# A change to a kernel

A Trainium2 kernel in raw Bass. Each change is traced through the code before it is run; then its result is given, and at the end why.

## The inputs

From the reference program:

~~~python
D_MODEL = 1024
BATCH = 1
SEQ = 256
DEPTH = 2
HEAD_DIM = 64
ROPE_THETA = 10000.0
NORM_EPS = 1e-6
GMLP_GROUPS = 4
GMLP_WIDTH = GMLP_GROUPS * HEAD_DIM
GMLP_CHUNK = 128
DIL_CONFIGS = ((128, 1), (512, 4), (2048, 16))
DIL_HEADS_PER_GROUP = 4
DIL_HEADS = DIL_HEADS_PER_GROUP * len(DIL_CONFIGS)
DIL_WIDTH = DIL_HEADS * HEAD_DIM
DIL_OUT_WIDTH = DIL_HEADS_PER_GROUP * HEAD_DIM
EVEN_IN = 2 * GMLP_WIDTH + 3 * DIL_WIDTH
EVEN_OUT = GMLP_WIDTH + DIL_OUT_WIDTH
MOBA_HEADS = 12
MOBA_WIDTH = MOBA_HEADS * HEAD_DIM
MOBA_BLOCK = 256
MOBA_TOPK = 3
MOBA_Q_CHUNK = 16
CONV_WIDTH = 256
CONV_TAPS = 3
ODD_IN = 3 * MOBA_WIDTH + 3 * CONV_WIDTH
ODD_OUT = MOBA_WIDTH + CONV_WIDTH
D_FF = 2816
N_EXPERTS = 8
TOP_K = 2
D_FF_EXPERT = 3584
N_EVEN = (DEPTH + 1) // 2
N_ODD = DEPTH // 2
kernel_name = "hybrid_gmlp_dilated_moba_shortconv_moe"
_drawn_inputs = setup_inputs
def setup_inputs(seed: int = 0) -> dict:
    key = jax.random.key(seed)
    ks = jax.random.split(key, 22)
    def nrm(k, shape, scale):
        return jax.random.normal(k, shape, jnp.float32) * scale
    def gain(k, shape):
        return 1.0 + 0.02 * jax.random.normal(k, shape, jnp.float32)
    ne, no = N_EVEN, N_ODD
    return {
        'x': nrm(ks[0], (BATCH, SEQ, D_MODEL), 1.0),
        'norm_mix': gain(ks[1], (DEPTH, D_MODEL)),
        'norm_ffn': gain(ks[2], (DEPTH, D_MODEL)),
        'w_in_ab': nrm(ks[3], (ne, D_MODEL, EVEN_IN), D_MODEL ** -0.5),
        'gmlp_v_gain': gain(ks[4], (ne, GMLP_WIDTH)),
        'gmlp_ws': nrm(ks[5], (ne, GMLP_GROUPS, GMLP_CHUNK, GMLP_CHUNK), GMLP_CHUNK ** -0.5),
        'gmlp_bs': 1.0 + 0.1 * jax.random.normal(ks[6], (ne, GMLP_GROUPS, GMLP_CHUNK), jnp.float32),
        'dil_q_gain': gain(ks[7], (ne, HEAD_DIM)),
        'dil_k_gain': gain(ks[8], (ne, HEAD_DIM)),
        'w_out_ab': nrm(ks[9], (ne, EVEN_OUT, D_MODEL), EVEN_OUT ** -0.5),
        'ffn_w_gate': nrm(ks[10], (ne, D_MODEL, D_FF), D_MODEL ** -0.5),
        'ffn_w_up': nrm(ks[11], (ne, D_MODEL, D_FF), D_MODEL ** -0.5),
        'ffn_w_down': nrm(ks[12], (ne, D_FF, D_MODEL), D_FF ** -0.5),
        'w_in_cd': nrm(ks[13], (no, D_MODEL, ODD_IN), D_MODEL ** -0.5),
        'moba_q_gain': gain(ks[14], (no, HEAD_DIM)),
        'moba_k_gain': gain(ks[15], (no, HEAD_DIM)),
        'conv_w': nrm(ks[16], (no, CONV_TAPS, CONV_WIDTH), CONV_TAPS ** -0.5),
        'w_out_cd': nrm(ks[17], (no, ODD_OUT, D_MODEL), ODD_OUT ** -0.5),
        'router_w': nrm(ks[18], (no, D_MODEL, N_EXPERTS), D_MODEL ** -0.5),
        'moe_w_gate': nrm(ks[19], (no, N_EXPERTS, D_MODEL, D_FF_EXPERT), D_MODEL ** -0.5),
        'moe_w_up': nrm(ks[20], (no, N_EXPERTS, D_MODEL, D_FF_EXPERT), D_MODEL ** -0.5),
        'moe_w_down': nrm(ks[21], (no, N_EXPERTS, D_FF_EXPERT, D_MODEL), D_FF_EXPERT ** -0.5),
    }
def setup_inputs(seed=0):
    import zlib
    import numpy as np
    out = dict(_drawn_inputs(seed))
    spreads = {}
    factors = {'gmlp_v_gain': 3.596,
     'dil_q_gain': 3.278,
     'dil_k_gain': 4.932,
     'moba_q_gain': 8.0,
     'moba_k_gain': 8.0}
    for name, (base, spread) in spreads.items():
        noise = np.random.default_rng([zlib.crc32(name.encode()), seed]).standard_normal(out[name].shape)
        drawn = base * np.exp(spread * noise) if base else spread * noise
        out[name] = __import__('jax').numpy.asarray(drawn.astype(out[name].dtype))
    for name, factor in factors.items():
        out[name] = (out[name] * factor).astype(out[name].dtype)
    return out
~~~

## The kernel

This version passes the check below. Parts that the changes do not touch are left out, as marked.

~~~python
from contextlib import ExitStack
import numpy as np
import concourse.bass as bass
from concourse import mybir
F32 = mybir.dt.float32
F32R = mybir.dt.float32r
BF16 = mybir.dt.bfloat16
I32 = mybir.dt.int32
ACT = mybir.ActivationFunctionType
ALU = mybir.AluOpType
AX = mybir.AxisListType
P = 128
SEQ, D = 256, 1024
TT = SEQ // P
KD = D // P
HD = 64
# ... lines 17 to 19 left out
HEADS = 12
QW = HEADS * HD
CW = 256
FF = 2816
FE = 3584
NE = 8
# ... lines 26 to 28 left out
RING = 7
TILE = 4096
UNIT = 1024
SPLITS = 4
AHEAD = 2
SLAB = 512
PHASE, FFN_PHASE = 32, -64
SLABS = FE // SLAB
JOB_TILES = 3 * SLABS
JOB_UNITS = JOB_TILES * TILE // UNIT
JOBS_MAX = NE + 3
JCOLS = JOBS_MAX + 1
C_ID, C_IOTA, C_UP, C_ONE = 0, 128, 256, 384
# ... lines 42 to 48 stand in the diff
R_MIX, R_FFN, R_BS, R_CONV = 0, 16, 32, 36
R_ROWS = R_CONV + 6
B_DQ, B_DK, B_MQ, B_MK, B_GV = 0, 64, 128, 192, 256
def constant_tables():
# ... lines 53 to 61 left out
    for t in range(TT):
        rows = slice(t * P, t * P + P)
        c[:, C_COS + t * HD:C_COS + (t + 1) * HD] = np.concatenate([cos[rows], cos[rows]], 1)
        c[:, C_SIN + t * HD:C_SIN + (t + 1) * HD] = np.concatenate([-sin[rows], sin[rows]], 1)
    e = np.arange(NE)
    c[:, C_LT:C_LT + 64] = (e[None, :] < e[:, None]).reshape(1, 64)
# ... lines 68 to 73 stand in the diff
        q = (t * P + p)[:, None]
        k = np.arange(keys)[None, :]
        for g, (window, dil) in enumerate(((128, 1), (512, 4), (2048, 16))):
# ... lines 77 to 121 left out
def decoder_trunk(nc, x, norm_mix, norm_ffn, w_in_ab, gmlp_v_gain, gmlp_ws, gmlp_bs, dil_q_gain, dil_k_gain,
# ... lines 123 to 126 left out
    U_MOE, T_MOE = len(units), len(tiles)
# ... lines 128 to 131 left out
    with ExitStack() as ctx:
        base = (nc.sbuf_base + 31) // 32 * 32
        place = [base]
        def at(name, shape, dt, offset):
            return nc.alloc_sbuf_tensor_at(name, [P, *shape], dt, offset=offset)
        def keep(name, shape, dt=F32):
            size = int(np.prod(shape)) * (2 if dt == BF16 else 4)
            t = at(name, shape, dt, place[0])
            place[0] += (size + 31) // 32 * 32
            return t
        raw = keep("raw_ring", [RING, TILE])
        wh = keep("w_hi", [SPLITS, UNIT], F32R)
        wl = keep("w_lo", [SPLITS, UNIT], F32R)
        xres = keep("x_residual", [TT, D])
        cst = keep("const", [C_COLS])
        colpar = keep("col_params", [48])
# ... lines 148 to 154 stand in the diff
        rope_t = keep("rope_tables", [4, TT, HD])
        rowpar = keep("row_params", [512])
        row_scale = at("row_scale", [2, SEQ], F32, place[0])
        ws_t = keep("gmlp_wT", [GG, P])
# ... lines 159 to 164 left out
        R1 = R0 + 16384
# ... lines 166 to 170 left out
        xs = at("x_scaled", [TT, D], F32, R1)
# ... lines 172 to 202 left out
        xg_hi = at("xg_hi", [KD, P], F32R, R0)
        xg_lo = at("xg_lo", [KD, P], F32R, R0 + 4096)
        msg = at("moe_silu", [2, SLAB], F32, R0 + 8192)
        mh = at("moe_h", [2, SLAB], F32, R0 + 12288)
        mh_lo = at("moe_hT_lo", [2, 4, P], F32R, R1)
        mh_hi = at("moe_hT_hi", [2, 4, P], F32R, R1 + 12288)
# ... lines 209 to 221 stand in the diff
        def sem(name):
            return ctx.enter_context(nc.semaphore(name))
# ... lines 224 to 229 left out
        hi_ready, lo_ready, unit_used = sem("hi_ready"), sem("lo_ready"), sem("unit_used")
# ... lines 231 to 245 left out
        head_ms, head_std, head_rstd = sem("head_ms"), sem("head_std"), sem("head_rstd")
        q_roped, k_roped = sem("q_roped"), sem("k_roped")
# ... lines 248 to 258 stand in the diff
        p_scaled, p_scaled_pool, p_recip = sem("probs_scaled"), sem("probs_scaled_pool"), sem("recip_ready")
        c_p_scaled, c_p_scaled_pool, c_recip = sem("c_probs_scaled"), sem("c_probs_scaled_pool"), sem("c_recip_ready")
# ... lines 261 to 269 left out
        pick_ready, gather_done, xg_hi_ready, xg_lo_ready = (
            sem("pick_ready"), sem("gather_done"), sem("xg_hi_ready"), sem("xg_lo_ready"))
# ... lines 272 to 274 left out
        last_done, last_added = sem("last_done"), sem("last_added")
        last_hi, last_lo = sem("last_hi"), sem("last_lo")
# ... lines 277 to 283 stand in the diff
        MX, NM, LS, RL = 240, 264, 288, 312
        def head_sums(at_, which, t):
# ... lines 286 to 294 stand in the diff
            t, r0, n, c0, w = units[u]
            _, nrow, ncol = tiles[t]
# ... lines 297 to 332 left out
        job_steps = [("g", 0), ("u", 0)]
# ... lines 334 to 352 left out
        def c_rope_part(eng, link, scratch, which, t, h0, n, roped, rooted=True):
# ... lines 354 to 361 left out
            for a, b in ((0, HH), (HH, 0)):
                ins = eng.tensor_tensor(t2[:, :, a:a + HH], v[:, :, b:b + HH],
                                        sin[:, a:a + HH].unsqueeze(1).broadcast_to([P, n, HH]), ALU.mult)
            link(ins)
            if not rooted:
                ins = eng.tensor_tensor(v, t1, t2, ALU.add)
            else:
                link(eng.tensor_tensor(t1, t1, t2, ALU.add))
                rs = head_sums(HRS, which, t)[:, h0:h0 + n]
                ins = eng.tensor_tensor(v, t1, rs.unsqueeze(2).broadcast_to([P, n, HD]), ALU.mult)
# ... lines 372 to 401 left out
        def _(sp):
# ... lines 403 to 406 left out
            def job_loads(e, j, static_first, begin=0, stop=JOB_TILES):
                for i in range(begin, stop):
                    kind, s = job_steps[i]
                    if static_first and i == RING:
                        store_rows()
                    if static_first and i < RING:
                        sp.wait_ge(lo_ready, tile_last[T_MOE - RING + i] + 1)
                    else:
                        sp.wait_ge(lo_ready, j * JOB_UNITS + (U_MOE + (i - RING + 1) * (TILE // UNIT)))
                    if kind == "d":
                        src = moe_w_down[0, e, s * SLAB:(s + 1) * SLAB, :]
                        dst = raw[:, i % RING, :].rearrange("p (k f) -> p k f", k=4)
                    else:
                        w = moe_w_gate if kind == "g" else moe_w_up
                        src = w[0, e, :, s * SLAB:(s + 1) * SLAB]
                        dst = raw[:, i % RING, :].rearrange("p (k f) -> p k f", k=KD)
                    if len(src.shape) == 3:
                        src = src.rearrange("o (k p) f -> p (o k) f", p=P)
                    else:
# ... lines 426 to 433 stand in the diff
            for t, (src, nrow, ncol) in enumerate(tiles):
                if t >= RING:
                    sp.wait_ge(lo_ready, tile_last[t - RING] + 1)
                if t == T_MOE - 1:
                    job_loads(0, 0, True, 0, EARLY)
                    sp.wait_ge(s_done, C_O0 + C_N)
                    sp.wait_ge(pT_done, C_O0 + 8)
                dst = raw[:, t % RING, 0:nrow * ncol].rearrange("p (k f) -> p k f", f=ncol)
                if t == 0:
                    for q in range(4):
                        sp.dma_start(dst[:, 2 * q:2 * q + 2, :], src[:, 2 * q:2 * q + 2, :]).then_inc(
                            quarter_loaded[q] if q < 3 else slot_loaded[0], 16)
                    sp.dma_start(xres[:, 1, :], x[0, P:2 * P, :]).then_inc(x_loaded[1], 16)
                else:
                    sp.dma_start(dst, src).then_inc(slot_loaded[t % RING], 16)
# ... lines 449 to 478 left out
        def _(pool):
# ... lines 480 to 484 left out
            def step(ins):
                n[0] += 1
                ins.then_inc(pool_chain, 1)
                pool.wait_ge(pool_chain, n[0])
# ... lines 489 to 534 left out
            for back in (1, 2):
                for c in range(2):
                    step(pool.tensor_scalar(conv_s[:, 0:SEQ - back], conv_z[:, c, 0:SEQ - back],
                                            taps[2 - back][:, c:c + 1], None, ALU.mult))
                    step(pool.tensor_tensor(conv_y[:, c, back:SEQ], conv_y[:, c, back:SEQ],
                                            conv_s[:, 0:SEQ - back], ALU.add))
            pool.wait_ge(cv_copied, 2)
# ... lines 542 to 559 stand in the diff
                    in_=y[:, :], in_offset=None, bounds_check=SEQ + P - 1, oob_is_err=True,
# ... lines 561 to 570 stand in the diff
            with pool.Fori(1, jobs) as j:
                one = pool.snap(pool.to_reg(j))
                pool.wait_ge(zeroed, 1)
                pool.wait_ge(home_ready, one)
# ... lines 575 to 588 stand in the diff
            def three(out_, sh, sl, mh_, ml_, start, stop):
                pe.matmul(out_, sh, mh_, start=start, stop=False)
                pe.matmul(out_, sh, ml_, start=False, stop=False)
                return pe.matmul(out_, sl, mh_, start=False, stop=stop)
            def setup_mix():
                pe.wait_ge(ident_loaded, 16)
                pe.wait_ge(mix_loaded, 16)
                pe.transpose(ps[:, 5, 0:16], par_rows[0:16, :], cst[0:16, 0:16]).then_inc(setup_pe, 1)
            def setup_columns():
                pe.wait_ge(par_loaded, 48)
                pe.transpose(ps[:, 6, 0:R_ROWS], par_rows[0:R_ROWS, :], cst[0:R_ROWS, 0:R_ROWS]).then_inc(setup_pe, 1)
# ... lines 600 to 1076 left out
            pe.wait_ge(sel_ready, 2)
            pe.matmul(ps[:, 5, 8:16], ones, sel[0], start=True, stop=False)
# ... lines 1079 to 1097 stand in the diff
                    pe.wait_ge(hT_lo, SLABS * j + i)
                for c in range(4):
                    mm = pe.transpose(ps[:, 4, c * P:(c + 1) * P], mh[:, i % 2, c * P:(c + 1) * P], ident)
# ... lines 1101 to 1103 left out
            def job(j, m):
                for v, (kind, i) in enumerate(job_steps):
                    if kind == "g" and i >= 2:
                        pe.wait_ge(silu_ready, SLABS * j + (i - 1))
                    if kind == "u" and i >= 2:
                        pe.wait_ge(h_ready, SLABS * j + (i - 1))
# ... lines 1110 to 1114 left out
                    for q in range(4):
# ... lines 1116 to 1128 left out
                        else:
                            b = (0 if kind == "g" else 2) + i % 2
                            for r in range(2):
                                k = 2 * q + r
                                cs = slice(r * 512, r * 512 + 512)
                                mm = three(bank(b), xg_hi[:, k, :], xg_lo[:, k, :], wh[:, w % SPLITS, cs],
                                           wl[:, w % SPLITS, cs], k == 0, k == KD - 1)
                        mm.then_inc(unit_used, 1)
                        if kind == "d" and i == SLABS - 2 and q == 1:
# ... lines 1138 to 1159 stand in the diff
                for t in range(TT):
                    pe.matmul(bank(QUARTER_BANKS[half * TT + t]), pick_t[:, t, :], y_hi[:, cs], start=True, stop=False)
# ... lines 1162 to 1166 left out
        def _(act):
# ... lines 1168 to 1239 left out
            def evict(u_end, c, m, ncol, layer):
                b = (c % 2) * 2
                act.wait_ge(unit_used, u_end)
                dst = pqk[:, :, m * 512:m * 512 + ncol] if m < 3 else pv[:, :, (m - 3) * 512:(m - 3) * 512 + ncol]
# ... lines 1244 to 1246 left out
            def square(dst, which, r):
                at_ = which * QW + r * 6 * HD
# ... lines 1249 to 1500 left out
            for half in range(2):
                act.wait_ge(xt_done, 15 + half)
                act.activation(raw_t[:, 4 * half:4 * half + 4, P:2 * P], ps[:, 6 + half, :].rearrange("p (k f) -> p k f", k=4),
                               ACT.Copy).then_inc(raw_ready_act, 1)
# ... lines 1505 to 1508 left out
            def first_gathered():
                for k in range(KD):
                    if k % 2 == 0:
                        act.wait_ge((first_pair_done, gather_done)[k // 2 % 2], k // 4 + 1)
                    g = gain_rows[3] + k
                    ins = act.activation(xg_hi[:, k, :], ps[:, PAIR_BANKS[k // 2], (k % 2) * P:(k % 2 + 1) * P], ACT.Copy,
# ... lines 1515 to 1527 stand in the diff
                act.wait_ge(hT_done, SLABS * j + (i + 1))
# ... lines 1529 to 1534 stand in the diff
            for t in range(TT):
                ins = act.activation(rt[:, T_EXP + t:T_EXP + t + 1], rt[:, T_DIFF + t:T_DIFF + t + 1], ACT.Exp,
                                     scale=small[:, RS + t:RS + t + 1])
# ... lines 1538 to 1544 stand in the diff
                    moe_split_hi(act, j, SPLITS - 1)
                for v, (kind, i) in enumerate(job_steps):
                    for w in range(4 * v + SPLITS, min(4 * v + 4 + SPLITS, JOB_UNITS + SPLITS - 1)):
                        if kind == "d" and i == SLABS - 2 and w == 4 * v + SPLITS + 2:
                            turned_h(j, SLABS - 1)
                        moe_split_hi(act, j, w)
                    if kind == "g":
                        act.wait_ge(unit_used, j * JOB_UNITS + (U_MOE + 4 * v + 4))
                        if i >= 2:
                            act.wait_ge(h_ready, SLABS * j + (i - 1))
# ... lines 1555 to 1571 stand in the diff
                    act.wait_ge(unit_used, later * JOB_UNITS + (U_MOE + JOB_UNITS))
                act.activation(y_hi[:, half * 512:(half + 1) * 512], bank(6 + half), ACT.Copy,
                               scale=rt[:, T_GSLOT:T_GSLOT + 1]).then_inc(last_hi, 1)
        @block.vector
        def _(dve):
            chain = [0]
            def link(ins):
                chain[0] += 1
                ins.then_inc(dve_chain, 1)
                dve.wait_ge(dve_chain, chain[0])
            def x_lo(n, t, half):
                dve.wait_ge(xt_hi, 4 * n + 2 * t + half + 1)
                for kk in range(4):
                    k = 4 * half + kk
                    g = gain_rows[n] + k
                    ins = dve.scalar_tensor_tensor(
# ... lines 1588 to 1658 left out
            def head_squares(layer, which, r, src):
                dve.wait_ge(sq_ready, 4 * layer + 2 * which + r + 1)
                at_ = HSS + 8 + which * TT * HEADS
# ... lines 1662 to 1748 left out
            def attention():
# ... lines 1750 to 1771 left out
                def scale(n):
# ... lines 1773 to 1790 left out
                for g in range(GG):
                    ins = dve.scalar_tensor_tensor(
# ... lines 1793 to 1895 left out
            def residual(n, t):
# ... lines 1897 to 1900 left out
                for half in range(2):
                    v = xres[:, t, half * 512:(half + 1) * 512]
                    if n == 0:
                        ins = dve.tensor_tensor(v, v, bank(2 * t + half), ALU.add)
                    else:
                        ins = dve.scalar_tensor_tensor(out=v, in0=bank(4 + 2 * t + half), scalar=small[:, RS + t:RS + t + 1],
# ... lines 1907 to 1990 left out
            def r(c, n=1):
                return rt[:, c:c + n]
            def r2(c):
                return rt[:, c:c + TT * NE]
# ... lines 1995 to 2009 left out
            def positions(t):
# ... lines 2011 to 2014 left out
                dve.tensor_scalar(pick[:, t, :], cst[:, C_IOTA:C_IOTA + P], r(T_JP + t * JCOLS), None,
                                  ALU.is_equal).then_inc((first_pick, pick_ready)[t], 1)
            dve.wait_ge(zeroed, 1)
# ... lines 2018 to 2024 left out
            link(ins)
# ... lines 2026 to 2053 stand in the diff
            def first_gathered():
                for k in range(KD):
# ... lines 2056 to 2058 left out
                    ins = dve.scalar_tensor_tensor(
                        out=xg_lo[:, k, :], in0=ps[:, PAIR_BANKS[k // 2], (k % 2) * P:(k % 2 + 1) * P],
                        scalar=colpar[:, g:g + 1], in1=xg_hi[:, k, :].bitcast(F32), op0=ALU.mult, op1=ALU.subtract)
                    if k % 2 == 1:
                        ins.then_inc((first_pair_lo, xg_lo_ready)[k // 2 % 2], 1)
            def turned_h(j, i):
                dve.wait_ge(hT_hi, SLABS * j + (i + 1))
                dve.tensor_tensor(mh_lo[:, i % 2, :, :], ps[:, 4, :].rearrange("p (c f) -> p c f", c=4),
                                  mh_hi[:, i % 2, :, :].bitcast(F32), ALU.subtract).then_inc(hT_lo, 1)
            def gate_times_up(j, v, i):
                dve.wait_ge(silu_ready, SLABS * j + (i + 1))
                dve.wait_ge(unit_used, j * JOB_UNITS + (U_MOE + 4 * v + 4))
                if i >= 2:
                    dve.wait_ge(hT_done, SLABS * j + (i - 1))
                dve.tensor_tensor(mh[:, i % 2, :], msg[:, i % 2, :], bank(2 + i % 2), ALU.mult).then_inc(h_ready, 1)
            def y_out(m):
                dve.wait_ge(unit_used, m * JOB_UNITS + (U_MOE + JOB_UNITS))
# ... lines 2076 to 2085 stand in the diff
                link(dve.tensor_scalar(r(T_DEN, TT), r(T_EXP, TT), 1.0, None, ALU.add))
# ... lines 2087 to 2131 stand in the diff
            def job(j, m):
                if m is not None:
# ... lines 2134 to 2136 left out
                for v, (kind, i) in enumerate(job_steps):
                    for w in range(4 * v + SPLITS, min(4 * v + 4 + SPLITS, JOB_UNITS + AHEAD)):
                        if kind == "d" and i == SLABS - 2 and w == 4 * v + SPLITS + 2:
                            turned_h(j, SLABS - 1)
# ... lines 2141 to 2167 stand in the diff
            dve.wait_ge(meta_ready, 1)
# ... lines 2169 to 2174 stand in the diff
                dve.scalar_tensor_tensor(out=y_lo[:, cs], in0=bank(6 + half), scalar=rt[:, T_GSLOT:T_GSLOT + 1],
                                         in1=y_hi[:, cs].bitcast(F32), op0=ALU.mult, op1=ALU.subtract).then_inc(last_lo, 1)
            dve.wait_ge(sums_loaded, 16)
            for n in range(2 * TT):
# ... lines 2179 to 2181 left out
                dve.tensor_tensor(v, v, bank(QUARTER_BANKS[n]), ALU.add).then_inc(last_added, 1)
# ... lines 2183 to 2196 left out
        args.append(nc.dram_tensor(name, a.shape, mybir.dt.from_np(a.dtype), kind="ExternalInput").ap())
# ... lines 2198 to 2201 left out
~~~

## The check

Each version is built for the chip and then run in the instruction-level simulator with its race detector on. The run must end, and the outputs must be finite and agree with the reference within bounds. A version can fail by a data race, a semaphore race, a deadlock, NaN or inf, wrong values, a read of memory that it has not written, or a refusal by the build. The simulator fills memory that was never written with NaN and refuses most reads of bytes that still belong to an earlier tile. The race detector takes semaphore waits and drains, with what follows from them, as order. Queue order serves between TensorE's matmuls and transposes, except in the row-tile case below; on another engine it does not order a compute instruction's write after an earlier compute instruction's read, whatever the distance. It also counts as data races, when nothing orders them, two engines on one PSUM bank and 32-partition quadrant, reads included; two matmuls from different row tiles of one tiling mode into one bank and quadrant; and two Pool instructions in which different Q7 cores both read or both write the same 16 partitions, the cores being counted from each operand's start partition. A wait on an engine's compute instruction covers its earlier compute instructions. Most reads of SBUF or PSUM bytes last written under another tensor's name are refused, padding included.

## Change 1, to the kernel above

~~~diff
--- before.py
+++ after.py
@@ -42,7 +42,10 @@
 C_COS, C_SIN, C_LT = 512, 640, 768
 C_TOK = C_LT + 64
 C_SPARE = C_TOK + 2
-C_COLS = C_SPARE + 1
+C_QUAD = C_SPARE + 1
+C_COLS = C_QUAD + 1
+QUADS, QROWS = 4, 32
+QD = D // QUADS
 EMPTY = 1024
 M_DIL0, M_DIL1, M_CAUSAL = 0, 384, 1152
 M_COLS = M_CAUSAL + 256
@@ -68,6 +71,7 @@
     for t in range(TT):
         c[:, C_TOK + t] = p + t * P - EMPTY
     c[:, C_SPARE] = p + SEQ
+    c[:, C_QUAD] = p // QROWS
     m = np.zeros((P, M_COLS), np.float32)
     for t, base in ((0, M_DIL0), (1, M_DIL1)):
         keys = P * (t + 1)
@@ -148,7 +152,7 @@
         router = keep("router", [KD, NE])
         small = keep("small", [352])
         meta = keep("meta", [8], I32)
-        slot_row = keep("slot_row", [1], I32)
+        slot_row = keep("slot_row", [QUADS], I32)
         home_row = keep("home_row", [1], I32)
         spare = keep("spare", [1])
         msk = keep("masks", [M_COLS], BF16)
@@ -209,13 +213,20 @@
         y = at("moe_y", [D], F32, R1 + 4096)
         y_hi = at("moe_y_hi", [D], F32R, R1 + 4096)
         y_lo = at("moe_y_lo", [D], F32R, R1 + 16384)
-        xg_rows = at("xg_rows", [D], F32, R1 + 8192)
+        xg_rows = at("xg_quarter_rows", [QUADS, QD], F32, R1 + 8192)
+        xg_t = at("xg_T", [KD, P], F32, R1 + 16384)
+        xs_quarters = [xg_rows, at("xs_quarters1", [QUADS, QD], F32, R1 + 16384)]
         pick = at("pick", [TT, P], F32, R1 + 20480)
         pick_t = at("pick_T", [TT, P], F32R, R1 + 21504)
         rt = at("routing", [520], F32, R1 + 22528)
         count_t = at("count_tables", [2, P], BF16, R1 + 24608)
         sel_b = at("selected", [TT, NE], BF16, R1 + 25120)
-        x_rows = nc.dram_tensor("x_rows", (SEQ, D), F32, kind="Internal").ap()
+        slot_fill = at("slot_fill", [JCOLS, 2], F32, R1 + 25152)
+        slot_quads = at("slot_quarters", [JCOLS, QUADS], I32, R1 + 25248)
+        homes = at("home_rows", [JCOLS], I32, R1 + 25440)
+        table_row = at("table_row", [2 * TT], I32, R1 + 25504)
+        x_rows = nc.dram_tensor("x_quarter_rows", (SEQ * QUADS, QD), F32, kind="Internal").ap()
+        slots = nc.dram_tensor("slot_table", (P * JCOLS, 2), F32, kind="Internal").ap()
         sums = nc.dram_tensor("row_sums", (SEQ + P, D), F32, kind="Internal").ap()
         ps = ctx.enter_context(nc.psum_tensor("psum", [P, 8, 512], F32))
         ident = cst[:, C_ID:C_ID + P]
@@ -248,11 +259,13 @@
         k0_roped, k1_roped = sem("k0_roped"), sem("k1_roped")
         gv_ms, gv_std, gv_rstd, gv_ready = sem("gv_ms"), sem("gv_std"), sem("gv_rstd"), sem("gv_ready")
         masks_loaded, x_rows_stored, x_rows_gathered = sem("masks_loaded"), sem("x_rows_stored"), sem("x_rows_gathered")
-        slot_row_done, slot_row_ready = sem("slot_row_done"), sem("slot_row_ready")
+        slot_row_ready, home_ready = sem("slot_row_ready"), sem("home_row_ready")
+        slots_filled, slots_indexed, slots_written = sem("slots_filled"), sem("slots_indexed"), sem("slots_written")
+        tables_loaded, tables_ready, xg_turned = sem("tables_loaded"), sem("tables_ready"), sem("xg_T_ready")
         xs_rows_ready, raw_ready = sem("xs_rows_ready"), sem("raw_T_ready")
         router_scaled, square_done = sem("router_scaled"), sem("square_done")
         last_ms, last_std, last_rstd = sem("last_ms"), sem("last_std"), sem("last_rstd")
-        rows_cleared = sem("rows_cleared")
+        xs_turned = sem("xs_quarters_ready")
         qkT_done, qkT_act, qkT_dve = sem("qkT_done"), sem("qkT_act"), sem("qkT_dve")
         gy_done, gcat_ready = sem("gy_done"), sem("gcat_ready")
         s_done, max_ready, p_ready = sem("scores_done"), sem("max_ready"), sem("probs_ready")
@@ -277,7 +290,6 @@
         sums_begun, rows_summed, sums_free, sums_loaded = (
             sem("row_sums_begun"), sem("rows_summed"), sem("row_sums_free"), sem("row_sums_loaded"))
         gate_row_ready, pickT_ready, zeroed = sem("gate_row_ready"), sem("pickT_ready"), sem("zeroed")
-        home_ready, gates_ready, srow_ready = sem("home_row_ready"), sem("gates_ready"), sem("slot_token_ready")
         out_stored = sem("out_stored")
         SS, MS, SD, RS = 0, 2, 4, 6
         HSS, HMS, HSD, HRS, HN = 16, 72, 128, 184, 56
@@ -286,9 +298,10 @@
             c = at_ + 8 + (which * TT + t) * HEADS
             return small[:, c:c + HEADS]
         T_SEL, T_RANK, T_GATE, T_LG, T_MX, T_DIFF, T_EXP, T_G1, T_G2, T_DEN = 0, 16, 32, 48, 64, 80, 82, 84, 86, 88
-        T_TMP, T_POS, T_OVER, T_OIDX, T_W, T_Q, T_JP, T_JG = 96, 112, 136, 144, 152, 176, 192, 216
-        T_F, T_CMP, T_CMP2 = 240, 256, 384
-        T_GTOK, T_GSLOT, T_SROW = 512, 516, 517
+        T_TMP, T_POS, T_OVER, T_OIDX, T_W, T_Q, T_JP = 96, 112, 136, 144, 152, 176, 192
+        T_STOK, T_SGATE, T_F, T_CMP, T_CMP2 = 208, 220, 240, 256, 384
+        T_PAIR, T_ROW, T_GSLOT = 448, 456, 516
+        T_QUADS, T_SLOTS = T_CMP, T_CMP2
         def bank(b, cols=512):
             return ps[:, b, 0:cols]
         def raw_unit(u):
@@ -426,8 +439,6 @@
                         src = src.rearrange("(k p) f -> p k f", p=P)
                     sp.dma_start(dst, src).then_inc(slot_loaded[i % RING], 16)
             def store_rows():
-                sp.wait_ge(xs_rows_ready, 2)
-                sp.dma_start(x_rows.rearrange("(t p) d -> p t d", p=P), xs[:, :, :]).then_inc(x_rows_stored, 16)
                 sp.wait_ge(res_added, 12)
                 sp.dma_start(sums[0:SEQ, :].rearrange("(t p) d -> p t d", p=P), xres[:, :, :]).then_inc(sums_begun, 16)
                 sp.dma_start(sums[SEQ:SEQ + P, :], xres[:, 0, :]).then_inc(sums_begun, 16)
@@ -542,18 +553,43 @@
             pool.tensor_tensor(conv_y[:, :, :], conv_y[:, :, :], conv_b[:, :, :], ALU.mult).then_inc(cv_ready, 1)
             pool.wait_ge(ct_lo, 7)
             pool.wait_ge(o_ready, C_PAIRS)
-            pool.memset(rt[:, T_JP:T_JP + TT * JCOLS], -1.0)
-            pool.tensor_copy(rt[:, T_GTOK:T_GTOK + 2 * TT].rearrange("p (t c) -> p t c", t=TT)[:, :, 1:2],
-                             cst[:, C_TOK:C_TOK + TT].unsqueeze(2))
-            pool.memset(rt[:, T_JG:T_JG + TT * JCOLS], 0.0).then_inc(zeroed, 1)
+            pool.memset(rt[:, T_GSLOT:T_GSLOT + 1], 0.0).then_inc(zeroed, 1)
             pool.tensor_copy(count_t[:, :, :],
                              cst[:, C_UP:C_UP + 2 * P].rearrange("p (n f) -> p n f", n=2)).then_inc(count_ready, 1)
-            pool.memset(xg_rows[:, :], 0.0).then_inc(rows_cleared, 1)
+            step(pool.memset(slot_fill[:, :, :], 0.0))
+            step(pool.memset(slot_fill[:, :, 0:1], float(EMPTY)))
+            pool.dma_start(slots.rearrange("(p j) c -> p (j c)", p=P),
+                           slot_fill[:, :, :].rearrange("p j c -> p (j c)")).then_inc(slots_filled, 16)
+            for t in range(TT):
+                pool.wait_ge(xs_rows_ready, t + 1)
+                pool.tensor_copy(xs_quarters[t][:, :, :].rearrange("p q (k i) -> p k q i", k=KD),
+                                 xs[:, t, :].rearrange("p (k q i) -> p k q i", k=KD, q=QUADS)).then_inc(xs_turned, 1)
+            for t in range(TT):
+                pool.wait_ge(xs_turned, t + 1)
+                pool.dma_start(x_rows[t * P * QUADS:(t + 1) * P * QUADS, :].rearrange("(p q) f -> p q f", q=QUADS),
+                               xs_quarters[t][:, :, :]).then_inc(x_rows_stored, 16)
+            def write_slots():
+                pool.wait_ge(slots_filled, 16)
+                pool.wait_ge(slots_indexed, 1)
+                for n in range(2 * TT):
+                    pool.indirect_dma_start(
+                        out=slots[:, :], out_offset=bass.IndirectOffsetOnAxis(ap=table_row[:, n:n + 1], axis=0),
+                        in_=rt[:, T_PAIR + 2 * n:T_PAIR + 2 * n + 2], in_offset=None,
+                        bounds_check=P * JCOLS - 1, oob_is_err=True).then_inc(slots_written, 16)
+            def load_slots():
+                pool.wait_ge(slots_written, 16 * 2 * TT)
+                pool.dma_start(rt[:, T_SLOTS:T_SLOTS + 2 * JCOLS],
+                               slots.rearrange("(p j) c -> p (j c)", p=P)).then_inc(tables_loaded, 16)
+                for q in range(QUADS):
+                    pool.dma_start(
+                        rt[q * QROWS:(q + 1) * QROWS, T_QUADS:T_QUADS + QUADS * 2 * JCOLS].rearrange("p (a f) -> p a f", a=QUADS),
+                        slots.rearrange("(a p j) c -> p a (j c)", a=QUADS, p=QROWS)).then_inc(tables_loaded, 16)
             def gather_rows():
-                pool.indirect_dma_start(
-                    out=xg_rows[:, :], out_offset=None, in_=x_rows[:, :],
-                    in_offset=bass.IndirectOffsetOnAxis(ap=slot_row[:, 0:1], axis=0),
-                    bounds_check=SEQ - 1, oob_is_err=False).then_inc(x_rows_gathered, 16)
+                for a in range(QUADS):
+                    pool.indirect_dma_start(
+                        out=xg_rows[:, a, :], out_offset=None, in_=x_rows[:, :],
+                        in_offset=bass.IndirectOffsetOnAxis(ap=slot_row[:, a:a + 1], axis=0),
+                        bounds_check=SEQ * QUADS - 1, oob_is_err=False).then_inc(x_rows_gathered, 16)
             def add_rows():
                 pool.indirect_dma_start(
                     out=sums[:, :], out_offset=bass.IndirectOffsetOnAxis(ap=home_row[:, 0:1], axis=0),
@@ -561,10 +597,14 @@
                     compute_op=ALU.add).then_inc(rows_summed, 16)
             pool.wait_ge(sums_begun, 32)
             pool.memset(spare[:, 0:1], 0.0).then_inc(sums_free, 1)
-            pool.wait_ge(x_rows_stored, 16)
-            pool.wait_ge(rows_cleared, 1)
-            pool.wait_ge(gather_done, 2)
-            pool.wait_ge(slot_row_ready, 2)
+            write_slots()
+            load_slots()
+            pool.wait_ge(tables_ready, 1)
+            pool.tensor_copy(rt[:, T_GSLOT:T_GSLOT + 1], rt[:, T_SGATE:T_SGATE + 1]).then_inc(gate_row_ready, 1)
+            pool.tensor_copy(home_row[:, 0:1], homes[:, 0:1]).then_inc(home_ready, 1)
+            pool.tensor_copy(slot_row[:, :], slot_quads[:, 1, :]).then_inc(slot_row_ready, 1)
+            pool.wait_ge(x_rows_stored, 16 * TT)
+            pool.wait_ge(slot_row_ready, 1)
             gather_rows()
             pool.wait_ge(meta_ready, 1)
             jobs = pool.value_load(meta[0:1, 0:1], min_val=NE, max_val=JOBS_MAX)
@@ -575,14 +615,20 @@
                 pool.wait_ge(y_act, one)
                 pool.wait_ge(y_dve, one)
                 add_rows()
+                pool.tensor_copy(rt[:, T_GSLOT:T_GSLOT + 1], rt[:, bass.ds(j + T_SGATE, 1)]).then_inc(gate_row_ready, 1)
                 added = pool.snap(pool.to_reg(16 * j))
                 pool.wait_ge(zeroed, 1)
                 pool.wait_ge(rows_summed, added)
                 pool.memset(spare[:, 0:1], 0.0).then_inc(sums_free, 1)
-                done = pool.snap(pool.to_reg(2 * j + 2))
+                pool.tensor_copy(home_row[:, 0:1], homes[:, bass.ds(j, 1)]).then_inc(home_ready, 1)
+                halves = pool.snap(pool.to_reg(2 * j))
                 pool.wait_ge(zeroed, 1)
-                pool.wait_ge(gather_done, done)
-                pool.wait_ge(slot_row_ready, done)
+                pool.wait_ge(xg_turned, halves)
+                pool.tensor_copy(slot_row[:, :], slot_quads[:, bass.ds(j + 1, 1), :].rearrange("p j a -> p (j a)")).then_inc(
+                    slot_row_ready, 1)
+                following = pool.snap(pool.to_reg(j + 1))
+                pool.wait_ge(zeroed, 1)
+                pool.wait_ge(slot_row_ready, following)
                 gather_rows()
         @block.tensor
         def _(pe):
@@ -1079,19 +1125,6 @@
             pe.matmul(ps[:, 5, 8:16], up, sel[1], start=False, stop=True)
             pe.matmul(ps[:, 5, 16:24], ones, sel[0], start=True, stop=False)
             pe.matmul(ps[:, 5, 16:24], ones, sel[1], start=False, stop=True).then_inc(cnt_done, 1)
-            def gather(j1):
-                pe.wait_ge(x_rows_gathered, 16 * j1)
-                for k in range(KD):
-                    mm = pe.transpose(ps[:, 1 if k < 4 else 3, (k % 4) * P:(k % 4 + 1) * P],
-                                      xg_rows[:, k * P:(k + 1) * P], ident)
-                    if k % 4 == 3:
-                        mm.then_inc(gather_done, 1)
-            def slot_rows(j1):
-                pe.wait_ge(pick_ready, j1 + 1)
-                for t in range(TT):
-                    mm = pe.matmul(ps[:, 5, 0:2], pick[:, t, :], rt[:, T_GTOK + 2 * t:T_GTOK + 2 * t + 2],
-                                   start=t == 0, stop=t == TT - 1)
-                mm.then_inc(slot_row_done, 1)
             def transpose_h(j, i):
                 pe.wait_ge(h_ready, SLABS * j + (i + 1))
                 if i >= 1:
@@ -1138,22 +1171,12 @@
                             transpose_h(j, SLABS - 1)
                     if kind == "g" and i >= 1:
                         transpose_h(j, i - 1)
-                    if kind == "g" and i == 1 and m is None:
-                        pe.wait_ge(gates_ready, 1)
-                        slot_rows(0)
-                    if kind == "g" and i == 4:
-                        pe.wait_ge(gate_row_ready, j + 1)
-                        pe.wait_ge(home_ready, j + 1)
-                        slot_rows(j + 1)
-                    if kind == "d" and i == SLABS - 2:
-                        gather(j + 1)
             job(0, None)
             pe.wait_ge(meta_ready, 1)
             later = pe.value_load(meta[0:1, 5:6], min_val=NE - 1, max_val=JOBS_MAX - 1)
             with pe.Fori(0, later) as m:
                 job(m + 1, m)
-            pe.wait_ge(xg_lo_ready, 2 * later + 4)
-            pe.wait_ge(pickT_ready, later + 1)
+            pe.wait_ge(pickT_ready, 1)
             for half in range(2):
                 cs = slice(half * 512, half * 512 + 512)
                 pe.wait_ge(last_hi, half + 1)
@@ -1515,13 +1538,13 @@
                                          scale=colpar[:, g:g + 1])
                     if k % 2 == 1:
                         ins.then_inc((first_pair_hi, xg_hi_ready)[k // 2 % 2], 1)
-            def gathered(j1):
+            def gathered(j):
+                act.wait_ge(unit_used, j * JOB_UNITS + (U_MOE + 4 * job_steps.index(("u", SLABS - 1)) + 4))
                 for k in range(KD):
                     if k % 4 == 0:
-                        act.wait_ge(gather_done, 2 * j1 + (k // 4 + 1))
+                        act.wait_ge(xg_turned, 2 * j + (k // 4 + 1))
                     g = gain_rows[3] + k
-                    ins = act.activation(xg_hi[:, k, :], ps[:, 1 if k < 4 else 3, (k % 4) * P:(k % 4 + 1) * P], ACT.Copy,
-                                         scale=colpar[:, g:g + 1])
+                    ins = act.activation(xg_hi[:, k, :], xg_t[:, k, :], ACT.Copy, scale=colpar[:, g:g + 1])
                     if k % 4 == 3:
                         ins.then_inc(xg_hi_ready, 1)
             def turned_h(j, i):
@@ -1529,6 +1552,7 @@
                 act.activation(mh_hi[:, i % 2, :, :], ps[:, 4, :].rearrange("p (c f) -> p c f", c=4), ACT.Copy).then_inc(hT_hi, 1)
             def y_out(m):
                 act.wait_ge(unit_used, m * JOB_UNITS + (U_MOE + JOB_UNITS))
+                act.wait_ge(gate_row_ready, m + 1)
                 act.wait_ge(sums_free, m + 1)
                 act.activation(y[:, 0:512], bank(6), ACT.Copy, scale=rt[:, T_GSLOT:T_GSLOT + 1]).then_inc(y_act, 1)
             act.wait_ge(diff_ready, 1)
@@ -1538,7 +1562,6 @@
             ins.then_inc(exp_ready, 1)
             first_gathered()
             act.preload_act_table(ACT.Silu)
-            act.wait_ge(x_rows_stored, 16)
             def job(j, m):
                 if m is not None:
                     y_out(m)
@@ -1555,17 +1578,15 @@
                         act.activation(msg[:, i % 2, :], bank(i % 2), ACT.Silu).then_inc(silu_ready, 1)
                         if i >= 1:
                             turned_h(j, i - 1)
-                        if i == 2:
-                            act.wait_ge(slot_row_done, j + 1)
-                            act.activation(rt[:, T_GSLOT:T_GSLOT + 1], ps[:, 5, 0:1], ACT.Copy).then_inc(gate_row_ready, 1)
                     if kind == "d" and i == SLABS - 2:
-                        gathered(j + 1)
+                        gathered(j)
             job(0, None)
             act.wait_ge(meta_ready, 1)
             later = act.value_load(meta[0:1, 5:6], min_val=NE - 1, max_val=JOBS_MAX - 1)
             with act.Fori(0, later) as m:
                 job(m + 1, m)
             act.wait_ge(y0_done, later + 1)
+            act.wait_ge(gate_row_ready, later + 1)
             act.wait_ge(sums_free, later + 1)
             for half in range(2):
                 if half == 1:
@@ -2026,28 +2047,20 @@
             mx = r2(T_MX).rearrange("p (t e) -> p t e", t=TT)
             dve.tensor_tensor(r(T_DIFF, TT).unsqueeze(2), mx[:, :, 1:2], mx[:, :, 0:1], ALU.subtract).then_inc(diff_ready, 1)
             positions(1)
-            def job_gates(jn):
-                for t in range(TT):
-                    c = jn + (T_JG + t * JCOLS)
-                    jg = rt[:, c:c + 1] if type(jn) is int else rt[:, bass.ds(c, 1)]
-                    ins = dve.tensor_copy(rt[:, T_GTOK + 2 * t:T_GTOK + 2 * t + 1], jg)
-                return ins
-            def choose(jn):
-                for t in range(TT):
-                    c = jn + (T_JP + t * JCOLS)
-                    jp = rt[:, c:c + 1] if type(jn) is int else rt[:, bass.ds(c, 1)]
-                    ins = dve.tensor_scalar(pick[:, t, :], cst[:, C_IOTA:C_IOTA + P], jp, None, ALU.is_equal)
-                ins.then_inc(pick_ready, 1)
-            def slot_rows(j1):
-                dve.wait_ge(slot_row_done, j1 + 1)
-                return dve.tensor_scalar(slot_row[:, 0:1], ps[:, 5, 1:2], float(EMPTY), None, ALU.add)
+            def turn_rows(j):
+                dve.wait_ge(x_rows_gathered, 16 * QUADS * j + 16 * QUADS)
+                rows = xg_rows[:, :, :].rearrange("p a (k i) -> p k a i", k=KD)
+                for half in range(2):
+                    k4 = slice(4 * half, 4 * half + 4)
+                    dve.transpose(xg_t[:, k4, :].rearrange("p k (a i) -> p k a i", a=QUADS),
+                                  rows[:, k4]).then_inc(xg_turned, 1)
             def gathered(j1):
                 for k in range(KD):
                     if k % 4 == 0:
                         dve.wait_ge(xg_hi_ready, 2 * j1 + (k // 4 + 1))
                     g = gain_rows[3] + k
                     ins = dve.scalar_tensor_tensor(
-                        out=xg_lo[:, k, :], in0=ps[:, 1 if k < 4 else 3, (k % 4) * P:(k % 4 + 1) * P],
+                        out=xg_lo[:, k, :], in0=xg_t[:, k, :],
                         scalar=colpar[:, g:g + 1], in1=xg_hi[:, k, :].bitcast(F32), op0=ALU.mult, op1=ALU.subtract)
                     if k % 4 == 3:
                         ins.then_inc(xg_lo_ready, 1)
@@ -2076,10 +2089,6 @@
                 dve.wait_ge(gate_row_ready, m + 1)
                 dve.wait_ge(sums_free, m + 1)
                 dve.tensor_scalar(y[:, 512:1024], bank(7), rt[:, T_GSLOT:T_GSLOT + 1], None, ALU.mult).then_inc(y_dve, 1)
-            def home_rows():
-                dve.tensor_scalar(home_row[:, 0:1], ps[:, 5, 1:2], float(EMPTY),
-                                  cst[:, C_SPARE:C_SPARE + 1], ALU.add, ALU.min).then_inc(home_ready, 1)
-                dve.tensor_scalar(rt[:, T_SROW:T_SROW + 1], ps[:, 5, 1:2], float(EMPTY), None, ALU.add).then_inc(srow_ready, 1)
             def gates():
                 dve.tensor_scalar(r2(T_TMP), r2(T_RANK), 0.5, None, ALU.is_lt)
                 dve.wait_ge(exp_ready, 1)
@@ -2087,45 +2096,55 @@
                 link(dve.reciprocal(r(T_G1, TT), r(T_DEN, TT)))
                 link(dve.tensor_tensor(r(T_G2, TT), r(T_G1, TT), r(T_EXP, TT), ALU.mult))
                 link(dve.tensor_tensor(r2(T_Q), r2(T_SEL), r2(T_TMP), ALU.subtract))
-                for t in range(TT):
-                    ins = dve.tensor_scalar(r(T_Q + t * NE, NE), r(T_Q + t * NE, NE), r(T_G2 + t), None, ALU.mult)
-                link(ins)
-                for t in range(TT):
-                    ins = dve.scalar_tensor_tensor(out=r(T_GATE + t * NE, NE), in0=r(T_TMP + t * NE, NE), scalar=r(T_G1 + t),
-                                                   in1=r(T_Q + t * NE, NE), op0=ALU.mult, op1=ALU.add)
-                link(ins)
-                for t in range(TT):
-                    ins = dve.tensor_copy(r(T_JG + t * JCOLS, NE), r(T_GATE + t * NE, NE))
-                link(ins)
-                job_gates(0).then_inc(gates_ready, 1)
             def job_map():
                 c1 = r(T_CMP, 64).rearrange("p (e f) -> p e f", e=NE)
                 link(dve.tensor_tensor(c1, r(T_OVER, NE).unsqueeze(1).broadcast_to([P, NE, NE]),
                                        cst[:, C_LT:C_LT + 64].rearrange("p (e f) -> p e f", e=NE), ALU.mult))
                 link(dve.tensor_reduce(r(T_OIDX, NE), c1, AX.X, ALU.add))
-                link(dve.scalar_tensor_tensor(out=r2(T_Q), in0=r2(T_SEL), scalar=-float(P), in1=r2(T_POS), op0=ALU.mult, op1=ALU.add))
                 for k in range(JOBS_MAX - NE):
                     ins = dve.scalar_tensor_tensor(out=r(T_W + k * NE, NE), in0=r(T_OIDX, NE), scalar=float(k), in1=r(T_OVER, NE),
                                                    op0=ALU.is_equal, op1=ALU.mult)
                 link(ins)
-                products = [0]
-                def dot(a, b, start, dst):
-                    at_ = T_CMP2 + products[0] * NE
-                    products[0] += 1
-                    return dve.tensor_tensor_reduce(r(at_, NE), a, b, 1.0, start, ALU.mult, ALU.add, dst)
                 for k in range(JOBS_MAX - NE):
-                    w = r(T_W + k * NE, NE)
-                    for t in range(TT):
-                        c = t * JCOLS + NE + k
-                        dot(r(T_Q + t * NE, NE), w, -1.0, r(T_JP + c))
-                        dot(r(T_GATE + t * NE, NE), w, 0.0, r(T_JG + c))
-                    ins = dot(cst[:, C_IOTA:C_IOTA + NE], w, 0.0, r(T_F + 2 + k))
+                    ins = dve.tensor_tensor_reduce(r(T_CMP2 + k * NE, NE), cst[:, C_IOTA:C_IOTA + NE], r(T_W + k * NE, NE), 1.0, 0.0,
+                                                   ALU.mult, ALU.add, r(T_F + 2 + k))
                 link(ins)
                 link(dve.tensor_reduce(r(T_F), r(T_OVER, NE), AX.X, ALU.add))
                 link(dve.tensor_scalar(r(T_F), r(T_F), float(NE), None, ALU.add))
                 dve.memset(r(T_F + 1), float(NE - 1))
                 link(dve.tensor_scalar(r(T_F + 5), r(T_F), -1.0, None, ALU.add))
                 dve.tensor_copy(meta[:, 0:6], r(T_F, 6)).then_inc(meta_ready, 1)
+            def table_rows():
+                experts = cst[:, C_IOTA:C_IOTA + NE]
+                link(dve.scalar_tensor_tensor(out=r(T_W, NE), in0=r(T_OIDX, NE), scalar=float(NE - P * JCOLS), in1=experts,
+                                              op0=ALU.add, op1=ALU.subtract))
+                for t in range(TT):
+                    at_ = T_CMP + t * NE
+                    dve.scalar_tensor_tensor(out=r(at_, NE), in0=r(T_POS + t * NE, NE), scalar=float(JCOLS), in1=experts,
+                                             op0=ALU.mult, op1=ALU.add)
+                    ins = dve.scalar_tensor_tensor(out=r(at_ + 2 * NE, NE), in0=r(T_POS + t * NE, NE), scalar=P + 0.5,
+                                                   in1=r(T_W, NE), op0=ALU.is_gt, op1=ALU.mult)
+                link(ins)
+                link(dve.tensor_tensor(r2(T_CMP), r2(T_CMP), r2(T_CMP + 2 * NE), ALU.add))
+                for t in range(TT):
+                    for c, chosen in enumerate((T_TMP, T_Q)):
+                        n = 2 * t + c
+                        ins = dve.tensor_tensor_reduce(r(T_CMP2 + n * NE, NE), r(chosen + t * NE, NE), r(T_CMP + t * NE, NE), 1.0,
+                                                       -float(JCOLS), ALU.mult, ALU.add, r(T_ROW + n))
+                link(ins)
+                pairs = r(T_PAIR, 4 * TT).rearrange("p (t c f) -> p t c f", t=TT, c=2)
+                dve.tensor_scalar(pairs[:, :, :, 0], cst[:, C_TOK:C_TOK + TT].unsqueeze(2).broadcast_to([P, TT, 2]),
+                                  float(EMPTY), None, ALU.add)
+                dve.tensor_copy(pairs[:, :, :, 1], r(T_G1, 2 * TT).rearrange("p (c t) -> p t c", c=2))
+                dve.tensor_copy(table_row[:, :], r(T_ROW, 2 * TT)).then_inc(slots_indexed, 1)
+            def tables():
+                dve.wait_ge(tables_loaded, 16 * (1 + QUADS))
+                quads = r(T_QUADS, QUADS * 2 * JCOLS).rearrange("p (a j c) -> p j a c", a=QUADS, j=JCOLS)
+                held = r(T_SLOTS, 2 * JCOLS).rearrange("p (j c) -> p c j", j=JCOLS)
+                dve.tensor_scalar(slot_quads[:, :, :], quads[:, :, :, 0], float(QUADS), cst[:, C_QUAD:C_QUAD + 1],
+                                  ALU.mult, ALU.add)
+                dve.tensor_scalar(homes[:, :], held[:, 0, :], cst[:, C_SPARE:C_SPARE + 1], None, ALU.min)
+                dve.tensor_copy(r(T_STOK, 2 * JCOLS).rearrange("p (c j) -> p c j", c=2), held).then_inc(tables_ready, 1)
             dve.tensor_scalar(r(T_OVER, NE), ps[:, 5, TT * NE:TT * NE + NE], P + 0.5, None, ALU.is_gt)
             moe_split_lo(dve, 0, 1)
             first_gathered()
@@ -2141,27 +2160,20 @@
                         if kind == "u" and w == 4 * v + SPLITS + 3:
                             gate_times_up(j, v, i)
                         moe_split_lo(dve, j, w)
-                    if kind == "u" and i == 0 and m is None:
+                    if m is None and (kind, i) == ("u", 1):
                         gates()
-                    if kind == "d" and i == 0 and m is None:
+                    if m is None and (kind, i) == ("d", 0):
                         job_map()
+                    if m is None and (kind, i) == ("u", 2):
+                        table_rows()
+                    if m is None and (kind, i) == ("d", 2):
+                        tables()
+                    if m is None and (kind, i) == ("g", 1):
+                        dve.wait_ge(xs_turned, TT)
                     if kind == "g" and i >= 1:
                         turned_h(j, i - 1)
-                    if kind == "g" and i == 2:
-                        dve.wait_ge(slot_row_done, j + 1)
-                        job_gates(j + 1)
-                        choose(j + 1)
-                        if m is not None:
-                            dve.wait_ge(sums_free, m + 2)
-                        dve.wait_ge(gate_row_ready, j + 1)
-                        home_rows()
-                    if kind == "g" and i == 4:
-                        slot_rows(j + 1).then_inc(slot_row_ready, 2)
-                        dve.wait_ge(srow_ready, j + 1)
-                        for t in range(TT):
-                            ins = dve.tensor_scalar(pick_t[:, t, :], cst[:, C_IOTA:C_IOTA + P], float(t * P),
-                                                    rt[:, T_SROW:T_SROW + 1], ALU.add, ALU.is_equal)
-                        ins.then_inc(pickT_ready, 1)
+                    if kind == "u" and i == SLABS - 2:
+                        turn_rows(j)
                     if kind == "d" and i == SLABS - 2:
                         gathered(j + 1)
             job(0, None)
@@ -2169,6 +2181,11 @@
             later = dve.value_load(meta[0:1, 5:6], min_val=NE - 1, max_val=JOBS_MAX - 1)
             with dve.Fori(0, later) as m:
                 job(m + 1, m)
+            for t in range(TT):
+                ins = dve.tensor_scalar(pick_t[:, t, :], cst[:, C_IOTA:C_IOTA + P], float(t * P),
+                                        rt[:, bass.ds(later + T_STOK, 1)], ALU.add, ALU.is_equal)
+            ins.then_inc(pickT_ready, 1)
+            dve.wait_ge(xg_lo_ready, 2 * later + 4)
             for half in range(2):
                 cs = slice(half * 512, half * 512 + 512)
                 dve.wait_ge(last_hi, half + 1)
~~~

### Trace

1. The hunks in order.
- Constants: `C_QUAD` = partition//32, `QD` = 256; `slot_row` grows to 4 int32.
- Map: `xg_rows` becomes [4,256] at R1+8192; `xg_t` and `xs_quarters[1]` sit at R1+16384. `slot_fill` to `table_row` take R1+25152..25520. DRAM gains `x_quarter_rows` and `slot_table`.
- Semaphores and `rt` columns: `T_STOK` 208, `T_SGATE` 220, `T_PAIR` 448, `T_ROW` 456; quarters at 256, slots at 384.
- SP loses the x row store. Pool gains the store, table scatter, table loads, four gathers, and gate/home/slot copies.
- PE loses `gather` and `slot_rows`. ACT `gathered` reads `xg_t`. DVE gains `turn_rows`, `table_rows`, `tables` and a late `pick_t`.

2. Space. `cst` goes from 835 to 836 columns, 3340 to 3344 bytes, both padded to 3360. `slot_row` stays in its 32 bytes. `slot_fill` has 12·2·4 = 96 bytes to 25248, `slot_quads` 192 to 25440, `homes` 48 to 25488, and `table_row` 25504..25520. No overlap is visible. Earlier tenants and the total are left out.

3. Does `T_STOK` collide with `T_JP`? JP's second row starts at 204, with eight columns to 211, and STOK covers 208..219. After `pick` no printed line reads those columns. The STOK write comes at the second down slab, behind many `link` waits. SGATE ends at 231, below `T_F` 240. Quarters take 256..351 and slots 384..407, clear of 448..459.

4. Slot arithmetic. The removed lines show POS is 1-based (start -1, minus P for overflow). The primary row is POS·12+e-12. Overflow adds oidx+8-1536-e, giving (POS-129)·12+8+oidx. POS=129, oidx=0 gives row 8, slot 0 of job 8. POS=1, e=7 gives row 7. `T_TMP` picks the first choice and `T_Q` = SEL-TMP the second; the lines that used to overwrite T_Q are gone. Pair n=2t+c holds token and G1 or G2, matching `T_PAIR + 2 * n`.

5. DVE hazards there. The new `T_W` follows linked reads in `job_map`. `T_CMP` is linked before its in-place add, and that before the dots. The pair writes have no link, but `slots_indexed` on a later DVE instruction covers them. The loads overwrite 256.. and 384.. only after Pool's `slots_indexed` wait, so the reads of CMP are finished.

6. Is the layout right after the transpose? `xs_quarters[p,q,k*32+i]` = xs[p,128k+32q+i], stored in DRAM row 4·token+q. Partition 32q+p' loads slots 32a+p', and `slot_quads` is 4·token+q. The gather therefore puts quarter q of slot 32a+p' on partition 32q+p', column block a. A 32×32 block transpose gives `xg_t[32q+i,k,32a+p']` = feature 128k+32q+i of slot 32a+p'. That is what the matmul wants. The Trainium skill (VectorE, three transpose paths) describes exactly this 32×32-only form into SBUF.

7. Do empty slots read unwritten memory? Their token is 1024, quarter row 4096+q > 1023, skipped by `oob_is_err=False`. The zeroing memset is gone. Yet `xs_quarters[0]` is `xg_rows` itself, so all 4 KiB were written under that name with finite values. Their gate is 0 and home is the spare row p+256. No NaN arises.

8. The quarter buffers. x rows are stored before gathering: two DMAs, wait 32. `xg_t` takes the bytes of `xs_quarters[1]`; `turn_rows(0)` waits for 64 gathered, after that wait, and transposes write all of `xg_t` before ACT reads it. `mh_lo` covers xs bytes 0..4095; DVE waits `xs_turned` 2 at ("g", 1) before `turned_h(0,0)`. y covers the rest; ACT's and DVE's `sums_free` waits follow Pool's own `xs_turned` waits.

9. Pool loop, first trip j=1: `y_act`, `y_dve` ≥ 1, add started, GSLOT rewritten (both readers done), `gate_row_ready` 2, `rows_summed` 16, `sums_free` 2, home rewritten after the add, `home_ready` 2. Then `xg_turned` 2 (job 0), slot_row of job 2, `slot_row_ready` 2, gathers to 128. `turn_rows(1)` waits 128. Middle j=5: `xg_turned` 10, gathers to 384 = 64·6. Last j=later: `slot_quads[later+1]`, at most index 11 of 12; gathers 64(later+1), the wait in job `later`. `gate_row_ready` ends at later+1, what the tail waits for.

10. `xg_hi` overwrite. The removed PE transposes used to order it. `gathered(j)` now waits for unit_used at the end of ("u",6), the last use of xg_hi. DVE writes lo after `xg_hi_ready`. DVE's read of `xg_t` after its own transpose is ordered through ACT. The next `turn_rows` write follows those reads through PE's later `unit_used`, provided PE's hidden start wait includes xg_lo.

11. Removed waits. PE's `xg_lo_ready` wait protected banks 1 and 3, which the gather no longer uses; `transpose_h(j, 6)` still waits for h 7j+7. DVE's copy of that wait protects `y_lo` over `xg_t`: first pass 2, plus 2(later+1), equals 2·later+4. ACT's `x_rows_stored` wait protected xs, which the waits of step 8 now cover; DVE's `sums_free` wait protected a copy now made by Pool in order with waits.

12. Could job 0 deadlock? DVE's `tables` needs Pool's scatter, which needs `sums_begun` from SP before the eighth tile and `slots_indexed` at ("u",2). With u2 before d2, both precede; the exact order of `job_steps` is left out.

13. The four scatters are unordered among themselves. Each (slot, job) row is used by one pair, so the bytes are disjoint, and the prefill is waited for. `slots_written` 64 and `tables_loaded` 80 are full totals. Whether a detector takes the whole `slots[:, :]` as written by each is not shown.

14. `pool.wait_ge(xs_rows_ready, t + 1)` splits a former wait for 2. Its increments are left out; two engines incrementing it with no order between them would break it. The earlier owner of R1+16384 is left out too.

15. Forecast: nothing printed fails. The riskiest access is the early Pool write at R1+16384, with its earlier tenants unseen; the later handover there is closed by `pool.wait_ge(x_rows_stored, 16 * TT)`. A data race is the main alternative. A pass is expected.

Verdict before the run: it passes the check (chance of passing: 66 in 100).

### Result

The version passed the check. It also gave the right result on a Trainium2 chip.

## Why change 1 passed

A near version failed with a data race:

~~~text
RaceCondition: Single-core race (core 0)
WRITE(moe_y_lo_118) without proper synchronization with prior op READ(xg_T_120) which is DVE instruction #1433, but this WRITE is only synchronized with DVE instructions through #1432.
[cut]
~~~

From that version to this one:

~~~diff
--- before.py
+++ after.py
@@ -2186,4 +2186,5 @@
                                         rt[:, bass.ds(later + T_STOK, 1)], ALU.add, ALU.is_equal)
             ins.then_inc(pickT_ready, 1)
+            dve.wait_ge(xg_lo_ready, 2 * later + 4)
             for half in range(2):
                 cs = slice(half * 512, half * 512 + 512)
~~~

`y_lo` and the new `xg_t` share the 4096 bytes at `R1 + 16384`. Every job's `gathered(j + 1)` ends with VectorE reading `xg_t` in `scalar_tensor_tensor`. After the last job no further job consumes that result, so no later `unit_used` can stand for those reads. The tail then writes `y_lo` on VectorE, having waited only for `last_hi`. The printed ScalarE tail waits (`y0_done`, `gate_row_ready`, `sums_free`, and `unit_used` before the second half) do not show the last reads finished.

The line that closes this is `dve.wait_ge(xg_lo_ready, 2 * later + 4)`. `first_gathered` gives 2 increments and jobs 0 to `later` give 2 each, so 2 + 2(later + 1) = 2·later + 4 is the last value, reached only when the final reads are complete.

The near version differs by that line alone. Its message names the pair: the write of `moe_y_lo_118` against the read of `xg_T_120`, DVE instruction #1433, with order only through #1432. The deciding rule is the check's: outside TensorE, queue order does not order a compute instruction's write after an earlier compute instruction's read. In the passing kernel before the change `gathered` read PSUM, so there was no such overlap. Whether the near version would go wrong on a chip is not run.

The trace in hindsight. The forecast was right. Step 11 decided it: it tied the VectorE wait to `y_lo` over `xg_t` and counted 2·later + 4, though step 15 named the early Pool write at the same address as the riskiest access. One false step, 3: "The STOK write comes at the second down slab". `tables()` runs at `("d", 2)`, and slabs count from 0, so it is the third. The pass settles the doubts of steps 12, 13 and 14 for this check: the order of `job_steps`, the four scatters, and the increments of `xs_rows_ready`. Steps 8, 10, 12 and 14 leaned on left-out lines.

To carry over. When a staging buffer moves from PSUM into SBUF bytes that a tail buffer reuses, check that the tail write waits on a semaphore raised by the last read, even on the same VectorE queue, and count it for the final prefetch that no later job consumes.
